# A change to a kernel

A Trainium2 kernel in raw Bass. Each change is traced through the code before it is run; then its result is given, and at the end why.

## The inputs

From the reference program:

~~~python
D_MODEL = 1024
BATCH = 1
SEQ = 512
DEPTH = 1
POOL_WINDOWS = (2, 4, 8, 16)
POOL_GROUPS = len(POOL_WINDOWS)
POOL_WIDTH = D_MODEL // 2
POOL_GW = POOL_WIDTH // POOL_GROUPS
N_HEADS = 16
HEAD_DIM = 64
N_KV_GROUPS = 2
HPG = N_HEADS // N_KV_GROUPS
NSA_WIDTH = N_HEADS * HEAD_DIM
KV_WIDTH = N_KV_GROUPS * HEAD_DIM
CMP_LEN = 32
CMP_STRIDE = 16
CMP_HIDDEN = 256
SEL_BLOCK = 64
N_SEL = 16
WINDOW = 512
Q_BLOCK = 64
SEL_BONUS = 1e4
NEG_INF = -1e30
ROPE_THETA = 10000.0
D_FF = 4 * D_MODEL
RMS_EPS = 1e-6
IN_SIZES = (POOL_WIDTH, NSA_WIDTH, KV_WIDTH, KV_WIDTH, KV_WIDTH, KV_WIDTH, KV_WIDTH, KV_WIDTH, 3 * N_HEADS, 2 * D_MODEL)
N_IN = sum(IN_SIZES)
IN_SPLITS = tuple(int(v) for v in np.cumsum(IN_SIZES)[:-1])
N_FOX_HEADS = 8
N_SB_HEADS = 8
FOX_WIDTH = N_FOX_HEADS * HEAD_DIM
SB_WIDTH = N_SB_HEADS * HEAD_DIM
N_GROUPS = 4
EXPERTS_PER_GROUP = 4
N_EXPERTS = N_GROUPS * EXPERTS_PER_GROUP
TOP_K_EXPERTS = 2
D_FF_EXPERT = D_MODEL // 2
Q_BLOCK_2 = 128
N_MOD = 6
def setup_inputs(seed=0):
    out = dict(first_inputs(seed))
    for name, value in second_inputs(seed + 1).items():
        if name != "x":
            out[name + "_2"] = value
    return out
def setup_inputs(seed=0):
    import zlib
    import numpy as np
    out = dict(_drawn_inputs(seed))
    spreads = {}
    factors = {'pe_k': 8.0,
     'pe_v': 2.815,
     'ada_b_2': 3.143,
     'norm1_g_2': 8.0,
     'b_forget_2': 8.0,
     'norm2_g_2': 4.841,
     'router_group_b_2': 64.0,
     'router_expert_b_2': 8.0,
     'final_g_2': 7.649}
    for name, (base, spread) in spreads.items():
        noise = np.random.default_rng([zlib.crc32(name.encode()), seed]).standard_normal(out[name].shape)
        drawn = base * np.exp(spread * noise) if base else spread * noise
        out[name] = jnp.asarray(drawn.astype(out[name].dtype))
    for name, factor in factors.items():
        out[name] = (out[name] * factor).astype(out[name].dtype)
    return out
~~~

## The kernel

This version passes the check below. Parts that the changes do not touch are left out, as marked.

~~~python
from contextlib import ExitStack
import numpy as np
import concourse.bass as bass
from concourse import mybir
F32 = mybir.dt.float32
F32R = mybir.dt.float32r
BF16 = mybir.dt.bfloat16
I32 = mybir.dt.int32
U32 = mybir.dt.uint32
ALU = mybir.AluOpType
ACT = mybir.ActivationFunctionType
AX = mybir.AxisListType.X
# ... lines 13 to 32 left out
    def up(self, *keys):
        self.n += self.step
        for k in keys:
            self.at[k] = self.n
        return self.sem, self.step
# ... lines 38 to 54 left out
class Psum:
    def __init__(self, aps):
        self.aps, self.bank, self.prev = aps, {}, {}
# ... lines 58 to 60 left out
    def take(self, key, banks):
# ... lines 62 to 65 left out
        return self.aps[i]
    def __getitem__(self, key):
        return self.aps[self.bank[key]]
# ... lines 69 to 122 left out
def build_program(nc, t, ctx):
    def sb(name, shape, dt=F32):
        return ctx.enter_context(nc.sbuf_tensor(name, shape, dt))
    def mark(name, step=1):
        m = Mark(ctx.enter_context(nc.semaphore(name)), step)
        marks.append(m)
        return m
# ... lines 130 to 138 left out
    PB = sb("PB", [128, 2, 1280])
# ... lines 140 to 156 left out
    small = sb("small", [128, 64])
    RT = sb("RT", [128, 704])
# ... lines 159 to 165 left out
    SLOTS = sb("SLOTS", [128, NUNIT, 2], U32)
    EXI = sb("EXI", [1, 8], I32)
    SLOT1 = sb("SLOT1", [128, 1], U32)
    SLOT23 = sb("SLOT23", [128, 2], U32)
    ps = Psum([ctx.enter_context(nc.psum_tensor(f"ps{i}", [128, 512], F32))[:, :] for i in range(8)])
    P = mark("pe_done")
    HI = mark("act_weights_hi")
    A = mark("act_done")
    LOV = mark("dve_weights_lo")
    V = mark("dve_done")
    LOP = mark("pool_weights_lo")
    G = mark("pool_done")
    XL = [mark(f"x_landed{i}", 16) for i in range(4)]
    LD = {n: mark(f"landed_{n}", 16) for n in (
        "vecs", "onesf", "identf", "rotT", "tab", "sltm", "maskb", "maskz", "maskt", "pe2", "mcb", "cw2",
        "ctb", "wp", "ict", "mod", "modt", "adab", "nf", "fb0", "fb1", "fb2", "fb3", "rw", "rk", "io", "src", "none", "g2r", "g2b", "gfb", "shr", "shb")}
    NONE = mark("slot_table_cleared", 16)
    ZERO = mark("last_unit_rows_cleared", 16)
    LAST = [mark(f"all_rows_landed{i}", 16) for i in range(4)]
    AGAIN = mark("out_stored_again", 16)
    SCAT = mark("slot_table_written", 16)
    SLOT = mark("slot_table_landed", 16)
    HST = mark("token_rows_stored", 16)
    XS = [mark(f"unit_rows_landed{i}", 16) for i in range(2)]
    XS3 = mark("fourth_unit_rows_landed", 16)
    YS = [mark(f"unit_rows_stored{i}", 16) for i in range(2)]
    XE = [mark(f"extra_rows_landed{i}", 16) for i in range(2)]
# ... lines 193 to 198 stand in the diff
    raws += [flat(M[:, 2 * j:2 * j + 2, :]) for j in range(4)] + [flat(PC[:, 2:4, :]), TB[:, 2, 0:1024]]
    NWIDE = NRAW + 14
    raws += [PB[:, 0, 0:1024], PB[:, 1, 0:1024], TB[:, 0, 0:1024], TB[:, 1, 0:1024]]
    NADA = len(raws) - NWIDE
    WCS = [NRAW + j for j in (0, 1, 4, 5, 6, 10, 12)] + [len(raws)]
    raws += [flat(PC[:, 0:2, :])]
    ring_of = {"w_c": 2, "ada": 1}
    before = [sum(p[0] not in ring_of for p in plan[:n]) for n in range(moe0 + 1)]
    wide = [NWIDE - 1, NWIDE - 2] + list(range(NRAW, NRAW + 7)) + [(before[moe0] + i) % NRAW for i in range(NRAW)]
    wide += [NRAW + 8, NRAW + 9, NRAW + 7, NRAW + 10, NRAW + 11]
    LANDED = [mark(f"raw_landed{i}", 16) for i in range(len(raws))]
    slot, raw_prev, held = {}, {}, {}
    spl, spl_prev, sheld, lo_by = {}, {}, {}, {}
    for n, (name, u, kind) in enumerate(plan):
        if n >= moe0:
            r = wide[(n - moe0) % NWIDE]
        else:
            r = WCS[u] if name == "w_c" else NWIDE + u % NADA if name == "ada" else before[n] % NRAW
        slot[n] = r
        raw_prev[n], held[r] = held.get(r), None if name == "w_c" else n
        if kind == "split":
            k = len(spl)
            spl[n], lo_by[n] = k % NSPL, "dve" if k in (0, 1, 2) else "pool"
            if n >= moe0:
                lo_by[n] = "dve"
            spl_prev[n], sheld[k % NSPL] = sheld.get(k % NSPL), n
    LOADS, SPLITS = [[] for _ in plan], [[] for _ in plan]
# ... lines 226 to 251 left out
    def hi_half(act, n):
# ... lines 253 to 255 left out
        act.activation(RS[:, spl[n], 0, :], raws[slot[n]], ACT.Copy).then_inc(*HI.up(n))
    def lo_half(eng, n, mark):
        s = spl[n]
        eng.wait_ge(*HI(n))
        if n == GATES:
            r, h = (a.rearrange("p (k c) -> p k c", c=128) for a in (raws[slot[n]], RS[:, s, 0, :]))
            eng.tensor_tensor(h[:, :, 64:112], r[:, :, 0:48], hif(h[:, :, 0:48]), ALU.subtract).then_inc(*mark.up(n))
            return
        eng.tensor_tensor(RS[:, s, 1, :], raws[slot[n]], hif(RS[:, s, 0, :]), ALU.subtract).then_inc(*mark.up(n))
# ... lines 265 to 276 left out
    NR = small[:, 32:56]
# ... lines 278 to 283 left out
    MZ = M[:, 7, :]
    PN = [[PB[:, 0, :], PB[:, 1, :]], [TB[:, 2, :], flat(M[:, 4:7, :])[:, 0:1280]]]
    F2 = PB[:, 0, 0:1024].rearrange("p (g n) -> p g n", g=2)
    FP = (PB[:, 1, 0:992], TB[:, 0, 0:992])
    CW2 = TB[:, 2, 0:384].rearrange("p (c n) -> p c n", c=2)
    CTB = TB[:, 2, 384:508]
    MCB = RAW2[:, 2, 0:128]
    HID, HTF = TB[:, 1, 0:256], TB[:, 1, 256:512]
    HT = [TB[:, 1, 256:512].rearrange("p (c n) -> p c n", c=2)[:, :, 64 * kv:64 * kv + 62] for kv in range(2)]
    T0, T1 = TB[:, 1, 512:574], TB[:, 1, 576:638]
    SCQ = [RAW2[:, 3, 0:512], RAW2[:, 3, 512:1024]]
    SCW = [RAW2[:, 7, 0:512], RAW2[:, 7, 512:1024]]
    SCS = [RAW2[:, 2, 128:160], RAW2[:, 2, 160:192]]
    gts = GTS.rearrange("p (i h b) -> p i h b", i=4, b=3)
    mcb = MCB.rearrange("p (i n) -> p i n", i=4)
    UU, UA, UB, UC = PB[:, 0, 0:512], PB[:, 0, 512:1024], PB[:, 1, 0:512], PB[:, 1, 512:1024]
    WP, ICT = TB[:, 0, 0:512], TB[:, 1, 0:64]
    CA = small[:, 8:16]
    ACC = [flat(M[:, 2 * j:2 * j + 2, :]) for j in range(4)] + [flat(PC[:, 2 * j:2 * j + 2, :]) for j in range(2)]
    MROW = [TAB[:, 0, :], TAB[:, 1, :], VV[:, 0, :]]
    MT = flat(VBK[:, :, :])[0:48, 0:128]
    ADB = RT[:, 512:560]
    QP = PC
    KP = [M[:, k, :] for k in range(4)] + [RAW2[:, 2 + k // 2, 512 * (k % 2):512 * (k % 2) + 512] for k in range(4)]
    VA = [VV[:, 0, :], VV[:, 1, :], TAB[:, 0, :], TAB[:, 1, :]]
    IB = [[M[:, 3, 384:512], M[:, 2, 256:512], M[:, 3, 0:384], M[:, 7, :]],
          [M[:, 1, 384:512], M[:, 2, 0:256], M[:, 1, 0:384], M[:, 0, :]]]
# ... lines 311 to 316 stand in the diff
    LG = RT[:, 560:640]
    WK = RT[:, 640:648].rearrange("p (k i) -> p k i", k=2)
    PICK = [[TMP[:, j, 128 * i:128 * i + 128] for i in range(4)] for j in (0, 3)]
    XIN1 = flat(VV[:, :, :])
    HROWS = [PB[:, 0, 0:1024], PB[:, 1, 0:1024], TB[:, 0, 0:1024], TB[:, 1, 0:1024]]
    XIN, YOUT = [PB[:, 0, 0:1024], PB[:, 1, 0:1024]], [TB[:, 0, 0:1024], TB[:, 1, 0:1024]]
    XH = [RH[:, :, 0:2, :], RH[:, :, 2:4, :]]
    AH = [RH[:, :, 4, :], RH[:, :, 5, :]]
    GU = [PC[:, 0, :], PC[:, 1, :]]
    PICKS = TMP[:, 0, :].rearrange("p (i n) -> p i n", i=4)
    PICKL = [TMP[:, 3, 256 * j:256 * j + 256].bitcast(BF16).rearrange("p (i n) -> p i n", i=4) for j in range(2)]
    TKB = MB[:, 64:72]
    IO4 = IO.unsqueeze(1).broadcast_to([128, 4, 128])
    PICKT = flat(VBK[:, :, :])
    OX = [[flat(PC[:, 0:2, :]), flat(PC[:, 2:4, :])], [flat(TMP[:, 0:2, :]), flat(TMP[:, 2:4, :])],
          [PB[:, 0, 0:1024], PB[:, 1, 0:1024]], [TB[:, 0, 0:1024], TB[:, 1, 0:1024]]]
    down14 = [raws[slot[IDX["w_down", (14, c)]]] for c in range(4)]
    OB = [down14[0:2], [flat(TMP[:, 0:2, :]), flat(TMP[:, 2:4, :])], down14[2:4], [PB[:, 0, 0:1024], PB[:, 1, 0:1024]]]
    GM_VECS = lambda base, k: vecs[:, base + k:base + k + 1]
    FIN = {i: QKV[i - 1:i] if i > 8 else QKV[{4: 0, 5: 1, 6: 3, 7: 5, 8: 6}[i]:{4: 1, 5: 3, 6: 5, 7: 6, 8: 8}[i]]
           for i in range(4, 14)}
    RB = (0, 1, 2, 3, 4, 5, 6)
    RG, at = {}, 0
    for name, w in (("gm", 4), ("gh", 16), ("gm2", 4), ("em", 64), ("es", 16), ("m1", 4), ("o1", 16), ("m1b", 4),
                    ("e2", 16), ("m2", 4), ("o2", 16), ("m2b", 4), ("o12", 16), ("oe0", 64), ("oe1", 64), ("rank", 80), ("xe", 16),
                    ("xa", 16), ("xi", 16), ("base", 16), ("vl", 64), ("pos", 8), ("ej", 8), ("cj", 112), ("mm", 64), ("gx", 16),
                    ("gs", 4), ("ex", 4), ("no0", 4), ("r0", 4), ("no1", 4), ("r1", 4), ("tk", 4), ("s0", 4), ("s1", 4), ("r15", 4), ("w15", 4), ("w15b", 4), ("no2", 4)):
        RG[name] = TMP[:, 1:3, :].rearrange("p a n -> p (a n)")[:, at:at + w]
        at += w
    for name in ("gh", "es", "o1", "e2", "o2", "o12", "gx"):
        RG[name] = RG[name].rearrange("p (i n) -> p i n", n=4)
    CMP_STEPS = {"soft": {20: 2, 25: 3}, "scores": {11: 0, 13: 1, 17: 2, 22: 3},
                 "turn": {12: 0, 14: 1, 18: 2, 23: 3}, "back": {15: 0, 17: 1, 21: 2, 26: 3}}
    def compressed(slot, **steps):
        for name in ("back", "turn", "soft", "scores"):
            if name in steps and slot in CMP_STEPS[name]:
                steps[name](CMP_STEPS[name][slot])
    def extra_units(eng, body):
# ... lines 355 to 360 stand in the diff
    def tensor(pe):
        ps.restart()
        def take(key, banks=ALL8):
            b = ps.take(key, banks)
            if ps.prev[key] is not None:
                pe.wait_ge(*freed(ps.prev[key]))
            return b
        def dense(name, u, R, k0, K, ready=None, banks=ALL8, between=()):
            n = IDX[name, u]
            s = spl[n]
            pe.wait_ge(*HI(n))
            for m in range(8 // K):
                key = (name, (8 // K) * u + m)
                b = take(key, banks)
                for k in range(K):
                    if k in between:
                        between[k]()
                    c = (m * K + k) * 128
                    wh, wl = RS[:, s, 0, c:c + 128], RS[:, s, 1, c:c + 128]
                    xh, xl = R[:, 0, k0 + k, :], R[:, 1, k0 + k, :]
                    if ready is not None and m == 0:
                        pe.wait_ge(*ready(k))
                    pe.matmul(b[:, :], wh, xh, start=(k == 0), stop=False)
                    pe.matmul(b[:, :], wh, xl, start=False, stop=False)
                    if m == 0 and k == 0:
                        pe.wait_ge(*lo(n))
                    last = pe.matmul(b[:, :], wl, xh, start=False, stop=(k == K - 1))
# ... lines 388 to 568 left out
        def nsa_scores(s):
# ... lines 570 to 574 left out
            for i in (3, 2, 0, 1):
                x, o = NBK[i]
                w = 128 * (i + 1)
                for a in range(2):
                    b = ps["ns", s, a, x] if o else take(("ns", s, a, x), ring(s))
                    h = slice(64 * a, 64 * a + 64)
# ... lines 581 to 629 left out
        for _ in range(14):
            pe.matmul(ps.aps[7][:, 0:128], M[:, 0, 0:128], M[:, 0, 0:128], start=True, stop=True)
# ... lines 632 to 755 left out
        def pair_scores(n):
# ... lines 757 to 759 left out
            for both in ((3, 2), (0, 1)):
                for i in both:
                    x, o = NBK[i]
                    for a in range(2):
                        b = ps["pk", n, a, x] if o else take(("pk", n, a, x), RB)
                        h = slice(64 * a, 64 * a + 64)
# ... lines 766 to 964 left out
        def up(u, name, bi):
            d = XH[u % 2]
            b = take((name, u), (bi,))
            for c in range(4):
                if u == 0 and name == "w_up":
                    if c == 1:
                        slot_list("list23", 2, 3)
                    elif c == 2:
                        prep(1)
                n = IDX[name, (u, c)]
                s = spl[n]
                pe.wait_ge(*HI(n))
                for kk in range(2):
                    k = 2 * c + kk
                    if k in (0, 4) and name == "w_gate":
                        pe.wait_ge(*V(("xh", u, k // 4)))
                    xh, xlo = (d[:, x, k // 4, 128 * (k % 4):128 * (k % 4) + 128] for x in (0, 1))
                    wh, wl = (RS[:, s, x, 512 * kk:512 * kk + 512] for x in (0, 1))
                    pe.matmul(b[:, :], xh, wh, start=(k == 0), stop=False)
                    pe.matmul(b[:, :], xlo, wh, start=False, stop=False)
                    if kk == 0:
                        pe.wait_ge(*lo(n))
                    last = pe.matmul(b[:, :], xh, wl, start=False, stop=(k == 7))
                last.then_inc(*P.up(("fed", n), (name, u)))
# ... lines 989 to 1065 left out
    def scalar(act):
        def evict(key, out, func=ACT.Copy, rows=slice(0, 128), cols=slice(0, 512), also=(), **kw):
# ... lines 1068 to 1071 left out
        def spread_root(key):
            act.wait_ge(*P(key))
            act.activation(RST, ps[key], ACT.Sqrt, bias=small[:, 0:1], scale=1.0 / D).then_inc(*A.up(("ev", key)))
        def root(key, col, src=None):
            act.wait_ge(*P(key))
            act.activation(NR[:, col:col + 4], ps[key][:, 0:4], ACT.Sqrt, bias=small[:, 0:1], scale=1.0 / D).then_inc(
# ... lines 1078 to 1080 left out
        act.activation(small[:, 24:25], small[:, 1:2], ACT.Copy).then_inc(*A.up("table"))
        act.wait_ge(*LD["vecs"](0))
        for k in range(8):
            if k % 2 == 0:
                act.wait_ge(*XL[k // 2](0))
            act.activation(RH[:, 0, k, :], X[:, k, :], ACT.Copy, scale=GM_VECS(VG_MIX, k)).then_inc(*A.up(("h", k)))
            if k in (1, 7):
                hi_half(act, k // 7)
        def rope_turn(u):
# ... lines 1090 to 1092 left out
            for r in range(0, 128, 32):
                f = r ^ 32
                act.activation(TMP[r:r + 32, 2 + u % 2, :], ps["w_qkv", u][f:f + 32, :], ACT.Copy,
                               scale=(0.125 if u < 8 else 1.0) * (1 if r & 32 else -1)).then_inc(
                    *A.up(("turned_halves", u), ("ev", ("w_qkv", u))))
        def fin(u):
# ... lines 1099 to 1102 left out
            elif pend[0] in (8, 9):
                act.wait_ge(*V(("k", pend[0])))
                for p in range(2):
                    act.activation(Kd[64 * p:64 * p + 64, pend[0] - 8, 1, :], Kd[64 - 64 * p:128 - 64 * p, pend[0] - 8, 0, :],
                                   ACT.Copy).then_inc(*A.up(("k", pend[0])))
            pend[0] = u
            if u == 14:
                act.wait_ge(*P(("w_qkv", 14)))
                act.activation(TMP[0:48, 2, :], ps["w_qkv", 14][64:112, :], ACT.Copy).then_inc(*A.up("glo"))
# ... lines 1112 to 1125 left out
        def nsa_weights(n):
            for a in range(2):
                for i in (3, 2, 0, 1):
# ... lines 1129 to 1131 left out
                    act.activation(pd, pd, ACT.Exp, bias=mx, scale=-1.0, accum_out=sm).then_inc(*A.up(("nex", n, a, i)))
        def nsa_scale(n, a):
            act.wait_ge(*V(("nwt", n, a)))
            pd = PN[n % 2][a][:, OFF[3]:OFF[3] + 512]
            act.activation(pd, pd, ACT.Copy, scale=stat[:, 2, 2 * (n % 2) + a, 3:4]).then_inc(*A.up(("npt", n, a)))
# ... lines 1137 to 1140 left out
        for i, u in enumerate(QKV):
# ... lines 1142 to 1160 left out
            if i == 7:
                act.wait_ge(*V("scz2"))
                for kv in range(2):
                    r = slice(64 * kv, 64 * kv + 62)
                    evict("ch", HID[r, :], ACT.Gelu_apprx_tanh, r, slice(0, 256), ["hid"])
# ... lines 1166 to 1172 left out
        for n in range(18):
# ... lines 1174 to 1179 left out
            for a in range(2):
                if 0 < n < 16:
                    nsa_scale(n, a)
                if 1 <= n <= 16:
                    evict(("ntp", n - 1, a, 2), TB[:, a, 1024:1280], cols=slice(0, 256))
                if a == 0 and n >= 3 and n % 2 == 1:
                    k = n // 2 - 1
                    act.wait_ge(*P(("npv", n - 2)))
                    act.activation(RA[:, 0, k, :], ps["o", k], ACT.Copy).then_inc(*A.up(("oh", k)))
# ... lines 1189 to 1197 left out
        def scaled_y(u):
            evict(("yp", u), PC[:, u, :], scale=GM_VECS(V_PS, u))
# ... lines 1200 to 1212 left out
        for u in range(4):
            act.wait_ge(*A(("ev", ("yp", u))))
            act.activation(RA[:, 0, u, :], PC[:, u, :], ACT.Copy).then_inc(*A.up(("yh", u)))
        def merged_hi(k, tag):
            act.wait_ge(*G((tag + "sum", k)))
            act.activation(RH[:, 0, k, :], M[:, k, :], ACT.Copy).then_inc(*A.up((tag, k)))
# ... lines 1219 to 1229 left out
        for m in range(8):
# ... lines 1231 to 1241 left out
            act.activation(RA[:, 0, m, :], X[:, m, :], ACT.Copy, scale=GM_VECS(VG_MLP, m)).then_inc(*A.up(("ha", m)))
        act.dma_start(ADB, t["adab"]).then_inc(*LD["adab"].up(0))
        act.activation(CA, vecs[:, V_C:V_C + 8], ACT.Sigmoid).then_inc(*A.up("ca"))
        for f in range(4):
            for m in range(8):
                splits_act(act, IDX["w_ff1", 8 * f + m])
                if f == m == 0:
                    act.wait_ge(*P(("rms", 2)))
                    act.activation(RST, ps["rms", 2], ACT.Identity, bias=small[:, 0:1], scale=1.0 / D).then_inc(
# ... lines 1251 to 1253 left out
                    act.activation(gsc[:, 24:32], gsc[:, 24:32], ACT.Sqrt, bias=small[:, 0:1]).then_inc(*A.up("gqr"))
# ... lines 1255 to 1264 left out
                act.activation(RH[:, 0, m, :], TMP[:, 2 + i, :], ACT.Copy).then_inc(*A.up(("fh", 8 * f + m)))
# ... lines 1266 to 1274 left out
            for m in range(8):
# ... lines 1276 to 1280 left out
                if f == 3:
                    act.wait_ge(*V(("ev", ("w_ff2", 24 + m))))
                    if m == 0:
# ... lines 1284 to 1286 left out
                        square("sq4a", 0, SQ2, scale=gsc[:, 24:25])
                    else:
                        if m >= 3:
                            act.wait_ge(*V(("sq4", m - 2)))
                        square("sq4a", m, TMP[:, 2 + m % 2, :], scale=gsc[:, 24 + m:25 + m])
# ... lines 1292 to 1295 left out
        act.activation(NR[:, 4:8], ps["rms", 4][:, 0:4], ACT.Sqrt, bias=small[:, 3:4], scale=1.0 / D).then_inc(
# ... lines 1297 to 1309 left out
        def pair_weights(n):
            if n >= 4:
                for x, o, w in SEGS:
                    for a in range(2):
# ... lines 1314 to 1317 left out
                        act.activation(b, b, ACT.Sigmoid, scale=-1.0).then_inc(*A.up(("pex", n, a, x)))
                return
            for a in range(2):
                for i in (3, 2, 0, 1):
# ... lines 1322 to 1324 left out
                    act.activation(pd, pd, ACT.Exp, bias=mx, scale=-1.0, accum_out=sm).then_inc(*A.up(("pex", n, a, i)))
        def pair_scale(n):
            for a in range(2):
                act.wait_ge(*V(("prc", n, a)))
                pd = PN[n % 2][a][:, OFP[3]:OFP[3] + 512]
                act.activation(pd, pd, ACT.Copy, scale=stat[:, 2, 2 * (n % 2) + a, 3:4]).then_inc(*A.up(("ppt", n, a)))
        def pair_narrow(n):
            for a in range(2):
                evict(("ptp", n, a, 2), TB[:, a, 1024:1280], cols=slice(0, 256))
        def pair_done(n):
            act.wait_ge(*P(("ppv", n)))
            act.activation(RA[:, 0, n, :], ps["po", n], ACT.Copy).then_inc(*A.up(("poh", n)))
        for u in range(3):
            projected("w2_qa", u, QP[:, u, :], scale=0.125)
# ... lines 1339 to 1341 left out
        evict(("w2_fa", 0), TMP[0:8, 0, :], ACT.Identity, slice(0, 8), bias=small[0:8, 27:28], also=["fy"])
# ... lines 1343 to 1345 left out
        act.activation(TMP[0:8, 1, :], TMP[0:8, 1, :], ACT.Exp, scale=-1.0).then_inc(*A.up("fexp"))
        act.wait_ge(*A("fexp"))
        act.activation(TMP[0:8, 1, :], TMP[0:8, 1, :], ACT.Ln, bias=small[0:8, 1:2]).then_inc(*A.up("fln"))
        evict(("w2_qa", 3), QP[:, 3, :], scale=0.125)
# ... lines 1350 to 1362 left out
        evict(("w2_qb", 0), QP[:, 0, :], scale=0.125)
# ... lines 1364 to 1366 left out
        projected("w2_qb", 1, QP[:, 1, :], scale=0.125)
# ... lines 1368 to 1372 left out
        evict(("w2_qb", 2), QP[:, 2, :], scale=0.125)
        pair_done(1)
        pair_narrow(2)
        projected("w2_qb", 3, QP[:, 3, :], scale=0.125)
# ... lines 1377 to 1435 left out
        for m in range(8):
            splits_act(act, IDX["w2_out", m])
            if m == 7:
                act.activation(small[:, 24:25], small[:, 1:2], ACT.Sqrt).then_inc(*A.up("root1"))
            elif m == 6:
                act.wait_ge(*G("sh"))
                act.activation(SH[0:96], SH[0:96], ACT.Copy, scale=1.0 / 32).then_inc(*A.up("sh_part"))
                act.wait_ge(*A("sh_part"))
                act.activation(SHIFTS, SH[0:96], ACT.Copy).then_inc(*A.up("shifts"))
# ... lines 1445 to 1453 left out
            act.activation(M[:, m, :], X[:, m, :], ACT.Copy, scale=gsc[:, 8 + m:9 + m]).then_inc(*A.up(("xg", m)))
# ... lines 1455 to 1464 left out
        act.activation(STACK[:, :, 0:3:2, :], NR[:, 0:4].unsqueeze(2).unsqueeze(3).broadcast_to([128, 4, 2, 32]), ACT.Copy).then_inc(
            *A.up("stack"))
        evict("roots", ROOTS, rows=slice(0, 96))
        act.wait_ge(*V(("rr", ("rms", 5))))
        for hf in range(2):
            for i in range(4):
                evict(("hr", i, hf), HROWS[i][:, 512 * hf:512 * hf + 512], scale=NRQ[:, i:i + 1], also=[("row", i, hf)])
                if hf == 1:
                    act.wait_ge(*A(("row", i, 1)))
                    act.dma_start(t["hs"][128 * i:128 * i + 128, :], HROWS[i]).then_inc(*HST.up("all"))
        hi_half(act, EARLY)
        def rows_hi(u, hf):
            act.wait_ge(*P(("xt", u, hf)))
            act.activation(XH[u % 2][:, 0, hf, :], ps["xt", u, hf], ACT.Copy).then_inc(*A.up(("xh", u, hf)))
# ... lines 1479 to 1492 left out
                if between and c == between[0]:
                    between[1](between[2])
        def turned(u):
            if u >= 2:
                act.wait_ge(*P(("dn", u - 2, 1)))
            act.wait_ge(*P(("at", u)))
            act.activation(AH[u % 2][:, 0, :], ps["at", u], ACT.Copy).then_inc(*A.up(("ah", u)))
        def experts(u0, u1):
            prep(u0)
            for u in range(u0, u1):
                if u == u1 - 1:
                    tiles("w_down", u - 1)
                tiles("w_gate", u)
                if u >= 2:
                    act.wait_ge(*P(("at", u - 2)))
                evict(("w_gate", u), GU[u % 2], ACT.Silu)
                if u == u0 + 1:
                    turned(u0)
                if u > 1 and u < u1 - 1:
                    prep(u + 1)
                tiles("w_up", u, None if u else (1, prep, 1))
                if u0 < u < u1 - 1:
                    tiles("w_down", u - 1, (2, prep, 2) if u == 1 else (1, turned, u) if u == u1 - 2 else None)
                if u > u0 and u != u1 - 2:
                    turned(u)
                if u == 9:
# ... lines 1519 to 1525 stand in the diff
            act.activation(O[i][1], O[i][0], ACT.Square, accum_out=ss).then_inc(*A.up((tag + "q1", i)))
            act.wait_ge(*A((tag + "q1", i)))
            act.activation(ss, ss, ACT.Sqrt, bias=small[:, 0:1], scale=1.0 / D).then_inc(*A.up((tag + "fin", i)))
# ... lines 1529 to 1538 stand in the diff
                squares(i, OX, "again_")
        extra_units(act, again)
    def vector(dve):
        def tt(out, a, b, op, *keys):
            dve.tensor_tensor(out, a, b, op).then_inc(*V.up(*keys))
        def after(*keys):
            for k in keys:
                dve.wait_ge(*V(k))
        def row_root(key, out=NR[:, 0:4]):
            dve.wait_ge(*A(("ev", key)))
            dve.reciprocal(out, NR[:, 0:4]).then_inc(*V.up(("rr", key)))
        def spread_inverse(key):
            dve.wait_ge(*A(("ev", key)))
            dve.reciprocal(RST, RST).then_inc(*V.up(("rr", key)))
        dve.memset(M[:, 0, 0:128], 0.0).then_inc(*V.up("idle"))
        dve.memset(small[:, 0:1], EPS).then_inc(*V.up("eps"))
        dve.memset(small[:, 1:2], 1.0).then_inc(*V.up("const"))
        dve.memset(small[:, 2:3], 0.0).then_inc(*V.up("const0"))
        dve.memset(small[:, 3:4], EPS * EPS).then_inc(*V.up("eps2"))
        for k in range(8):
            dve.wait_ge(*A(("h", k)))
            dve.scalar_tensor_tensor(RH[:, 1, k, :], X[:, k, :], GM_VECS(VG_MIX, k), hif(RH[:, 0, k, :]), ALU.mult,
                                     ALU.subtract).then_inc(*V.up(("h", k)))
            if k == 1:
                lo_half(dve, 0, LOV)
        lo_half(dve, 1, LOV)
        dve.memset(KCZ[:, :, :], 0.0).then_inc(*V.up("kcz0"))
# ... lines 1566 to 1587 left out
        def gate_sums():
            r = slice(0, 48)
# ... lines 1590 to 1594 left out
        def blocks(u):
# ... lines 1596 to 1602 left out
            for g in range(2):
                h = slice(64 * g, 64 * g + 64)
# ... lines 1605 to 1656 left out
        def compress_rot():
# ... lines 1658 to 1662 left out
            for g in range(2):
                for p in range(2):
                    h = slice(64 * p, 64 * p + 64)
# ... lines 1666 to 1700 left out
        def nsa_shift(n):
# ... lines 1702 to 1706 left out
            for i in (3, 2, 0, 1):
                x, o = NBK[i]
                w = 128 * (i + 1)
                for a in range(2):
                    dve.wait_ge(*P(("nsc", n, a, 0 if i == 2 else i)))
                    dve.tensor_tensor_reduce(out=PN[n % 2][a][:, OFF[i]:OFF[i] + w], in0=ps["ns", n, a, x][:, o:o + w],
                                             in1=MZ[:, 512 - w:512], scale=-1.0, scalar=3e38, op0=ALU.add, op1=ALU.min,
# ... lines 1714 to 1725 left out
            dve.tensor_copy(TB[:, a, 512 * x:512 * x + 512], ps[key]).then_inc(*V.up(("ev", key)))
# ... lines 1727 to 1902 left out
        for f in range(4):
            for m in range(8):
# ... lines 1905 to 1922 left out
                if f and m == 2:
                    dve.wait_ge(*P(("ada", f - 1)))
                    for c in range(4):
                        r = slice(32 * c, 32 * c + 1)
                        dve.tensor_copy(MROW[f - 1][r, :], ps["ada", f - 1][r, :]).then_inc(
                            *V.up(("mrow", f - 1, c), ("ev", ("ada", f - 1))))
            if f == 3:
# ... lines 1930 to 1933 left out
                dve.scalar_tensor_tensor(gsc[:, 0:8], modt[:, 8:16], small[:, 1:2], vecs[:, VG1:VG1 + 8], ALU.add,
                                         ALU.mult).then_inc(*V.up("g1s"))
                dve.scalar_tensor_tensor(gsc[:, 8:16], modt[:, 32:40], small[:, 1:2], vecs[:, VG2:VG2 + 8], ALU.add,
# ... lines 1937 to 1975 left out
        tt(small[0:32, 26:27], ps["shift_logits"][0:32, 0:1], vecs[0:32, V_BF + 1:V_BF + 2], ALU.add, "rc")
        tt(small[0:8, 27:28], ps["shift_logits"][0:8, 1:2], vecs[0:8, V_BF:V_BF + 1], ALU.add, "fb",
           ("ev", "shift_logits"))
        after("rc")
        dve.tensor_scalar(RD, identf[0:32, 0:32], small[0:32, 26:27], None, ALU.mult).then_inc(*V.up("rd"))
# ... lines 1981 to 1985 left out
        def pair_shift(n):
            for i in (3, 2, 0, 1):
                x, o = NBK[i]
                w = 128 * (i + 1)
                for a in range(2):
# ... lines 1991 to 1996 left out
                    dve.tensor_tensor_reduce(out=PN[n % 2][a][:, OFP[i]:OFP[i] + w], in0=ps["pk", n, a, x][:, o:o + w],
                                             in1=TMP[:, 2 * (n % 2) + a, 0:w], scale=-1.0, scalar=3e38, op0=ALU.add,
# ... lines 1999 to 2004 left out
        def pair_left(n):
            for i in (3, 2, 0, 1):
                x, o = NBK[i]
                w = 128 * (i + 1)
                for a in range(2):
# ... lines 2010 to 2012 left out
                    dve.tensor_tensor_scan(IB[a][i][:, ::-1], ps["pk", n, a, x][:, o:o + w][:, ::-1],
                                           small[:, 2:3].broadcast_to([128, w]), 1.0, ALU.mult, ALU.add).then_inc(
# ... lines 2015 to 2018 left out
            dve.tensor_copy(TB[:, a, 512 * x:512 * x + 512], ps[key]).then_inc(*V.up(("ev", key)))
# ... lines 2020 to 2030 left out
                dve.tensor_copy(VA[i], ps[name, i]).then_inc(*V.up(("ev", (name, i))))
# ... lines 2032 to 2106 left out
        for m in range(8):
# ... lines 2108 to 2118 left out
            elif m == 7:
                dve.wait_ge(*A(("sq5a", 7)))
                dve.wait_ge(*G(("sq5", 6)))
                for j in range(2):
                    h = slice(256 * j, 256 * j + 256)
# ... lines 2124 to 2243 left out
        dve.reciprocal(WK[:, 0, :], RG["gs"]).then_inc(*chain("wk0"))
        rtt(WK[:, 1, :], WK[:, 0, :], RG["ex"], ALU.mult, "wk")
# ... lines 2246 to 2272 left out
        def finish_rows(u):
            if u == 0:
                dve.wait_ge(*HST("all"))
# ... lines 2276 to 2297 left out
                if u > 1 and not last:
                    prep(u + 1)
                for c in range(4):
                    if last and c == 3:
                        activated(u)
                    splits_dve(dve, IDX["w_up", (u, c)])
                    if u == 0 and c == 1:
                        third_list()
                        prep(1)
                if not last:
                    activated(u)
                if u0 < u < u1 - 1:
                    tiles("w_down", u - 1, (2, prep, 2) if u == 1 else (1, turned, u) if u == u1 - 2 else None)
                if u > u0 and u != u1 - 2:
                    turned(u)
                if u0 < u < u1 - 1:
                    finish_rows(u - 1)
            tiles("w_down", u1 - 1)
        def activated(u):
            dve.wait_ge(*A(("ev", ("w_gate", u))))
            dve.wait_ge(*P(("w_up", u)))
            tt(GU[u % 2], GU[u % 2], ps["w_up", u], ALU.mult, ("ev", ("w_up", u)), ("gu", u))
        experts(0, 16)
        def last_root(i, tag):
            ss = small[:, 16 + i:17 + i]
            dve.wait_ge(*A((tag + "fin", i)))
            dve.reciprocal(ss, ss).then_inc(*V.up((tag + "q3", i)))
# ... lines 2325 to 2358 stand in the diff
            experts(16, NUNIT)
            finish_rows(NUNIT - 1)
            for i in range(4):
                A_, B_ = OX[i]
                dve.wait_ge(*LAST[i](1))
                for hf in range(2):
                    h = slice(512 * hf, 512 * hf + 512)
                    dve.wait_ge(*P(("xr", i, hf)))
                    dve.scalar_tensor_tensor(A_[:, h], A_[:, h], WK[:, 0, i:i + 1], ps["xr", i, hf], ALU.mult,
                                             ALU.add).then_inc(*V.up(("again_y1", i)))
                after(("again_y1", i))
                dve.scalar_tensor_tensor(A_, B_, WK[:, 1, i:i + 1], A_, ALU.mult, ALU.add).then_inc(*V.up(("again_y2", i)))
            for i in range(4):
                last_root(i, "again_")
                for hf in range(2):
                    result(i, hf, OX, "again_")
        extra_units(dve, again)
    def gpsimd(pool):
        def tt(out, a, b, op, *keys):
            pool.tensor_tensor(out, a, b, op).then_inc(*G.up(*keys))
        pool.wait_ge(*LOV(1))
        for dst, src, ld in ((identb[:, :], identf[:, :], "identf"), (maskb[:, :], PC[:, 2, 0:128], "maskb"),
                             (maskt[:, :], PC[:, 2, 128:256], "maskt"), (trib[:, :], sltm[:, :], "sltm"),
                             (onesb[:, :], onesf[:, :], "onesf")):
            pool.wait_ge(*LD[ld](0))
            pool.tensor_copy(dst, src).then_inc(*G.up("masks"))
        def fin(u):
# ... lines 2386 to 2533 left out
        pool.wait_ge(*NONE("all"))
        pool.wait_ge(*V("pos"))
        for j in range(8):
            if j == 1:
                pool.wait_ge(*V("list"))
                pool.wait_ge(*HST("all"))
                pool.indirect_dma_start(XIN1, None, t["hs"], bass.IndirectOffsetOnAxis(ap=SLOT1[:, 0:1], axis=0)).then_inc(*XS[1].up(1))
            pool.indirect_dma_start(t["tab_slots"], bass.IndirectOffsetOnAxis(ap=POS[:, j:j + 1], axis=0),
                                    SRC[:, 2 * j:2 * j + 2], None).then_inc(*SCAT.up("all"))
# ... lines 2543 to 2546 left out
        pool.wait_ge(*SCAT("all"))
        pool.dma_start(flat(SLOTS[:, :, :]), t["tab_slots"].rearrange("(p u) c -> p (u c)", p=128)).then_inc(*SLOT.up("all"))
        pool.wait_ge(*SLOT("all"))
# ... lines 2550 to 2557 left out
        def clear_last():
# ... lines 2559 to 2561 left out
            pool.indirect_dma_start(t["ys"], bass.IndirectOffsetOnAxis(ap=SLOTS[:, 15, 1:2], axis=0), XIN1, None,
                                    bounds_check=2 * S - 1, oob_is_err=False).then_inc(*ZERO.up("all"))
        def shares_of_last():
            pool.wait_ge(*V("in15"))
            pool.wait_ge(*V("wk"))
            tt(RG["r15"], RG["s0"], RG["s1"], ALU.add, "f15")
            pool.wait_ge(*G("f15"))
            pool.tensor_scalar(RG["r15"], RG["r15"], 1e6, -1e6, ALU.mult, ALU.add).then_inc(*G.up("n15"))
            pool.wait_ge(*G("n15"))
            tt(RG["r15"], RG["r15"], RG["rank"][:, 15:64:16], ALU.add, "r15")
            tt(RG["w15"], RG["s0"], WK[:, 0, :], ALU.mult, "w15a")
            tt(RG["w15b"], RG["s1"], WK[:, 1, :], ALU.mult, "w15b")
            pool.wait_ge(*G("w15b"))
            tt(RG["w15"], RG["w15"], RG["w15b"], ALU.add, "w15")
            pool.wait_ge(*G("w15"))
            for i in range(4):
                pool.tensor_scalar(PICK[1][i], IO, RG["r15"][:, i:i + 1], RG["w15"][:, i:i + 1], ALU.is_equal,
                                   ALU.mult).then_inc(*G.up("pick15"))
        def experts(u0, u1):
            first = max(u0, 2)
            if u0:
                load_x(first)
                load_x(first + 1)
            else:
                clear_last()
            for u in range(u0, u1):
                if u == 6:
                    shares_of_last()
                if first + 2 + u - u0 < u1:
                    load_x(first + 2 + u - u0)
# ... lines 2592 to 2597 stand in the diff
        extra_units(pool, again)
    def sync(sp):
        def late(n):
            name, (u, c), _ = plan[n]
            j = u - 16
            if j not in unit_of:
                unit_of[j] = sp.value_load(EXI[0:1, j:j + 1], min_val=0, max_val=15)
            return t[name][bass.ds(unit_of[j], 1), c, :, :].rearrange("a p n -> (a p) n")
        def load(n):
            name, u, _ = plan[n]
            r, before = slot[n], raw_prev[n]
            if name == "w_c":
                if r == NRAW + 12:
                    sp.wait_ge(*G("masks"))
            elif before is None and r >= NWIDE:
                sp.wait_ge(*P(("yp", 3)))
            elif before is None and r >= NRAW:
                if r < NRAW + 7:
                    sp.wait_ge(*P(("w2_sb", 7)))
                elif r == NRAW + 7:
                    sp.wait_ge(*XS[1](1))
                elif r < NRAW + 10:
                    sp.wait_ge(*P(("hr", 3, 0)))
                elif r < NRAW + 12:
                    sp.wait_ge(*XS[1](1))
                else:
                    sp.wait_ge(*P(("ppv", 7)))
            elif before is not None and plan[before][0] == "ada":
                sp.wait_ge(*V(("ada", plan[before][1])))
            elif before is not None and plan[before][2] == "raw":
                sp.wait_ge(*P(("fed", before)))
            elif before is not None:
                sp.wait_ge(*lo(before))
# ... lines 2631 to 2636 left out
            sp.dma_start(raws[r], src).then_inc(*LANDED[r].up(n))
# ... lines 2638 to 2641 left out
        def const(name, dst):
            sp.dma_start(dst, t[name]).then_inc(*LD[name].up(0))
        unit_of = {}
        for i in range(4):
            sp.dma_start(X[:, 2 * i:2 * i + 2, :], t["xT"][:, 2 * i:2 * i + 2, :]).then_inc(*XL[i].up(0))
# ... lines 2647 to 2658 left out
        def forget_rows(n):
            for a in range(2):
                f = 2 * (n % 2) + a
                if n >= 2:
                    sp.wait_ge(*V(("pmx", n - 2, a, 1)))
                sp.dma_start(TMP[:, f, :], t["nf"][2 * n + a:2 * n + a + 1, :].broadcast_to([128, 512])).then_inc(
                    *LD[f"fb{f}"].up(n))
        for n in range(first_ff, moe0):
            loads(plan[n][:2])
            if plan[n][:2] == ("w_ff1", 31):
                const("src", SRC[:, :])
                const("none", SLOTS[:, :, :])
                sp.wait_ge(*LD["none"](0))
                sp.dma_start(t["tab_slots"].rearrange("(p u) c -> p (u c)", p=128), flat(SLOTS[:, :, :])).then_inc(
                    *NONE.up("all"))
            elif plan[n][:2] == ("w2_ka", 0):
                sp.wait_ge(*V("fscan"))
                sp.dma_start(t["nf"], TMP[0:8, 3, :]).then_inc(*LD["nf"].up(0))
            elif plan[n][:2] == ("w2_ka", 1):
                sp.wait_ge(*LD["nf"](0))
                forget_rows(0)
                forget_rows(1)
            elif plan[n][:2] == ("w2_ka", 3):
                forget_rows(2)
            elif plan[n][:2] == ("w2_qb", 0):
                forget_rows(3)
        for n in range(moe0, always):
            loads(plan[n][:2])
            if plan[n][:2] == ("w_gate", (5, 0)):
                sp.wait_ge(*ZERO("all"))
                sp.dma_start(GF, t["final_g"].rearrange("(o n) -> o n", o=1).broadcast_to([128, 1024])).then_inc(
                    *LD["gfb"].up(0))
        def rows_of_tokens(O, landed):
            for i in range(4):
                for kk in range(2):
# ... lines 2694 to 2700 stand in the diff
                    sp.dma_start(t["out"][0, 128 * i:128 * i + 128, h], O[i][1][:, h]).then_inc(*stored.up("all"))
        for c in range(4):
            sp.wait_ge(*lo(IDX["w_down", (14, c)]))
        sp.wait_ge(*P(("xt", 15, 1)))
        sp.wait_ge(*A(("ev", "pick_t")))
        for u in (13, 14):
            sp.wait_ge(*YS[u % 2](u))
        rows_of_tokens(OB, GAT)
        results(OB, "", OUT)
        def again():
            for n in range(always, len(plan)):
                loads(plan[n][:2])
            for u in range(NUNIT - 2, NUNIT):
                sp.wait_ge(*XE[u % 2](u))
                sp.wait_ge(*YE[u % 2](u))
            sp.wait_ge(*YS[1](15))
            for m in LANDED:
                sp.wait_ge(m.sem, m.n)
            sp.wait_ge(*V(("y", NUNIT - 1)))
            rows_of_tokens(OX, LAST)
            results(OX, "again_", AGAIN)
# ... lines 2722 to 2727 stand in the diff
    for m in marks:
        m.counting, m.n = False, 0
    block = ctx.enter_context(nc.Block())
    block.sync(sync)
    block.tensor(tensor)
    block.scalar(scalar)
    block.vector(vector)
    block.gpsimd(gpsimd)
def tiles(w, pad=0):
    w = np.asarray(w)
    if pad:
        w = np.concatenate([w, np.zeros((w.shape[0], pad), w.dtype)], axis=1)
    K, N = w.shape[0] // 128, w.shape[1] // 128
    per = 8 // K
    a = w.reshape(K, 128, N // per, per, 128).transpose(2, 1, 3, 0, 4)
    return np.ascontiguousarray(a).reshape(N // per, 128, 1024)
def rows(w):
    w = np.asarray(w)
    K = w.shape[0] // 256
    return np.ascontiguousarray(w.reshape(K, 2, 128, 512).transpose(0, 2, 1, 3)).reshape(K, 128, 1024)
def cols(v, n):
    return np.asarray(v).reshape(n, 128).T
def constants():
    f = np.float32
    c = {}
    c["identf"] = np.eye(128, dtype=f)
    r = np.zeros((128, 128), f)
# ... lines 2755 to 2868 left out
~~~

## The check

Each version is built for the chip and then run in the instruction-level simulator with its race detector on. The run must end, and the outputs must be finite and agree with the reference within bounds. A version can fail by a data race, a semaphore race, a deadlock, NaN or inf, wrong values, a read of memory that it has not written, or a refusal by the build. The simulator fills memory that was never written with NaN and refuses most reads of bytes that still belong to an earlier tile.

## Change 1, to the kernel above

~~~diff
--- before.py
+++ after.py
@@ -193,6 +193,7 @@
     YE = [mark(f"extra_rows_stored{i}", 16) for i in range(2)]
     GAT = [mark(f"token_rows_landed{i}", 16) for i in range(4)]
     OUT = mark("out_stored", 16)
+    OUTA = mark("first_block_stored", 16)
     plan, moe0, always = make_plan(t)
     IDX = {(name, u): n for n, (name, u, _) in enumerate(plan)}
     raws = [RAW[:, i, :] for i in range(NRAW)] + [RAW2[:, i, :] for i in range(8)]
@@ -311,6 +312,7 @@
     FAW, FAS = TB[:, 2, 0:256], M[:, 7, :]
     RW, RK, IO = flat(VBK[:, :, :])[:, 0:256], flat(KCZ[:, :, :])[:, 0:96], flat(VBK[:, :, :])[:, 256:384]
     SUM4 = RK[:, 64:84]
+    GFP = (ps.aps[0][:, :], ps.aps[1][:, :])
     G2, GF, G2B = flat(TAB[:, :, :]), flat(VV[:, :, :]), flat(TMP[:, 2:4, :])
     SH, SHB = flat(VV[:, :, :]), flat(PC[:, 0:2, :])
     RD, RBW = KCZ[0:32, 3, 0:32], PE2[:, 0:20]
@@ -355,6 +357,7 @@
         eng.wait_ge(*V("exi"))
         with eng.If(eng.value_load(EXI[0:1, 7:8], min_val=0, max_val=7) > 0):
             eng.wait_ge(*OUT("all"))
+            eng.wait_ge(*OUTA("all"))
             body()
         with eng.Else():
             eng.nop()
@@ -1519,7 +1522,6 @@
                     evict("pick_t", PICKT)
             tiles("w_down", u1 - 1)
         experts(0, 16)
-        act.activation(small[:, 24:25], small[:, 1:2], ACT.Sqrt).then_inc(*A.up("root0"))
         def squares(i, O, tag):
             ss = small[:, 16 + i:17 + i]
             act.wait_ge(*V((tag + "y2", i)))
@@ -1529,10 +1531,25 @@
         def share(i):
             act.wait_ge(*GAT[i](1))
             act.activation(OB[i][0], OB[i][0], ACT.Copy, scale=WK[:, 0, i:i + 1]).then_inc(*A.up(("y0", i)))
-        for i in range(4):
+        for i in range(3):
             share(i)
-        for i in range(4):
-            squares(i, OB, "")
+        act.activation(small[:, 24:25], small[:, 1:2], ACT.Sqrt).then_inc(*A.up("root0"))
+        share(3)
+        act.activation(OB[3][1], OB[3][1], ACT.Copy, scale=WK[:, 1, 3:4]).then_inc(*A.up("other_of_3"))
+        act.wait_ge(*LD["gfb"](0))
+        for hf in range(2):
+            act.wait_ge(*V(("ev", ("z", 0, hf))))
+            act.activation(GFP[hf], GF[:, 512 * hf:512 * hf + 512], ACT.Copy).then_inc(*A.up(("gfp", hf)))
+        squares(0, OB, "")
+        squares(1, OB, "")
+        act.wait_ge(*V(("q3", 0)))
+        act.activation(OB[0][1], OB[0][0], ACT.Copy, scale=small[:, 16:17]).then_inc(*A.up("normed_of_0"))
+        squares(2, OB, "")
+        squares(3, OB, "")
+        for hf in range(2):
+            h = slice(512 * hf, 512 * hf + 512)
+            act.wait_ge(*G(("o", 0, hf)))
+            act.dma_start(t["out"][0, 0:128, h], OB[0][1][:, h]).then_inc(*OUTA.up("all"))
         def again():
             experts(16, NUNIT)
             for i in range(4):
@@ -2325,34 +2342,40 @@
         def result(i, hf, O, tag):
             h = slice(512 * hf, 512 * hf + 512)
             after((tag + "q3", i))
-            dve.scalar_tensor_tensor(O[i][1][:, h], O[i][0][:, h], small[:, 16 + i:17 + i], GF[:, h], ALU.mult,
+            if tag == "":
+                dve.wait_ge(*A(("gfp", hf)))
+            g = GFP[hf] if tag == "" else GF[:, h]
+            dve.scalar_tensor_tensor(O[i][1][:, h], O[i][0][:, h], small[:, 16 + i:17 + i], g, ALU.mult,
                                      ALU.mult).then_inc(*V.up((tag + "o", i, hf)))
         def others(i):
             dve.wait_ge(*A(("y0", i)))
             dve.scalar_tensor_tensor(OB[i][0], OB[i][1], WK[:, 1, i:i + 1], OB[i][0], ALU.mult, ALU.add).then_inc(
                 *V.up(("y1", i)))
         dve.wait_ge(*LD["gfb"](0))
-        others(0)
-        others(1)
+        for i in range(3):
+            others(i)
         finish_rows(15)
-        others(2)
         def last_rows(i, hf):
             h = slice(512 * hf, 512 * hf + 512)
-            after(("y1", i))
+            if i == 3:
+                dve.wait_ge(*G("y1_of_3"))
+            else:
+                after(("y1", i))
             dve.wait_ge(*P(("z", i, hf)))
             tt(OB[i][0][:, h], OB[i][0][:, h], ps["z", i, hf], ALU.add, ("y2", i), ("ev", ("z", i, hf)))
-        for i in range(4):
+        for i in range(2):
             for hf in range(2):
                 last_rows(i, hf)
-                if i == 0 and hf == 1:
-                    others(3)
-                if i >= 2:
-                    result(i - 2, hf, OB, "")
-            if i >= 1:
-                last_root(i - 1, "")
+        last_rows(2, 0)
+        last_root(0, "")
+        last_rows(2, 1)
+        last_root(1, "")
+        for hf in range(2):
+            result(1, hf, OB, "")
+        for hf in range(2):
+            last_rows(3, hf)
         for i in (2, 3):
-            if i == 3:
-                last_root(i, "")
+            last_root(i, "")
             for hf in range(2):
                 result(i, hf, OB, "")
         def again():
@@ -2592,6 +2615,12 @@
                 if u != 15:
                     store(u)
         experts(0, 16)
+        pool.wait_ge(*A("other_of_3"))
+        tt(OB[3][0], OB[3][0], OB[3][1], ALU.add, "y1_of_3")
+        pool.wait_ge(*A("normed_of_0"))
+        for hf in range(2):
+            h = slice(512 * hf, 512 * hf + 512)
+            tt(OB[0][1][:, h], OB[0][1][:, h], GF[:, h], ALU.mult, ("o", 0, hf))
         def again():
             store(15)
             experts(16, NUNIT)
@@ -2694,7 +2723,7 @@
                     r = 512 * kk + 128 * i
                     sp.dma_start(O[i][kk], t["ys"][r:r + 128, :]).then_inc(*landed[i].up(kk))
         def results(O, tag, stored):
-            for i in range(4):
+            for i in range(0 if tag else 1, 4):
                 for hf in range(2):
                     h = slice(512 * hf, 512 * hf + 512)
                     sp.wait_ge(*V((tag + "o", i, hf)))
@@ -2722,6 +2751,7 @@
             sp.wait_ge(*AGAIN("all"))
         extra_units(sp, again)
         sp.wait_ge(*OUT("all"))
+        sp.wait_ge(*OUTA("all"))
     engines = ((tensor, "tensor"), (scalar, "scalar"), (vector, "vector"), (gpsimd, "gpsimd"), (sync, "sync"))
     for body, _ in engines:
         body(Dry())
~~~

### Trace

1. The hunks in order.
 - `OUTA` is a new DMA semaphore, step 16.
 - `GFP` names PSUM banks 0 and 1, each [128, 512] F32.
 - `extra_units` gains an `OUTA` wait.
 - Scalar: `root0` moves behind three shares. `other_of_3`, two `gfp` copies, `normed_of_0` and two stores of rows 0 to 127 are added.
 - Vector: `others` runs for 0..2, `result` reads `GFP`, block 0 loses its `result`, and block 3 waits on G.
 - Gpsimd: an add on `OB[3]` and two multiplies on `OB[0][1]`.
 - Sync: `results` starts at block 1 in the main path, and a final `OUTA` wait is added.

2. `OUTA` counts. Only Scalar increments it: two stores, 16 each, under key "all", so the key ends at 32. The waits ask for 32. The Trainium skill's DMA page says only the full increment means that all data landed, and 32 is the full total of both stores. `OUT` now receives six stores, 96 in all; its key is computed from those same `stored.up("all")` calls in the dry pass. No intermediate value is waited on.

3. Does raising `others(2)` above `finish_rows(15)` close a cycle? `others(2)` waits `y0` of 2, which waits `GAT[2](1)`, value 32 after both kk DMAs. `rows_of_tokens` has no wait inside its loops, so block 2 needs the same conditions as blocks 0 and 1: `lo` of `w_down` 14, `xt` 15, `pick_t`, and `YS` for 13 and 14. `others(0)` and `others(1)` already stood before `finish_rows(15)` with those conditions, and none names unit 15's output rows. No edge to `finish_rows(15)` appears.

4. Scalar and Vector by hand.
 - Scalar does shares 0, 1, 2, `root0`, share 3 and `other_of_3`, then waits `gfb` and `("ev", ("z", 0, 0))`.
 - Vector does others 0, 1, 2, `finish_rows(15)`, then `last_rows(0, 0)`, which needs `y1` of 0 and P's `z`, nothing later on Scalar. That releases `gfp` 0, and `last_rows(0, 1)` releases `gfp` 1.
 - `squares(0)` runs on `y2` of 0, which is set at its hf 1 increment.
 - Vector goes on through block 1 and `last_rows(2, 0)`, then `last_root(0)` waits `fin` 0. Scalar supplies it before blocking on anything later, and `squares(1)` needs only `y2` of 1, already past.
 - Scalar then waits `q3` of 0, and Vector gives it after `fin` 0.
 - Vector's `last_root(1)` waits `fin` 1, which precedes that `q3` wait on Scalar.
 - `squares(2)` follows `last_rows(2, 1)`.
 - The last trip: `last_rows(3, hf)` waits `y1_of_3`, `squares(3)` follows `y2` of 3, then `last_root(2)` and `last_root(3)` take `fin` 2 and `fin` 3.
 - The order is acyclic.

5. Block 3's sum. Scalar scales `OB[3][0]` in `share(3)` after `GAT[3](1)`, so both halves have landed. It then scales `OB[3][1]` in place by `WK[:, 1, 3:4]`. Gpsimd waits `A("other_of_3")`, a later count on the strict FIFO Scalar queue, so both are done. It adds into `OB[3][0]`, and Vector waits `dve.wait_ge(*G("y1_of_3"))`. The product sum matches the old fused expression. Does `squares(3)`, which dumps into `OB[3][1]`, overtake Gpsimd's read? It waits `y2` of 3, behind `y1_of_3`; ordered.

6. Block 0's result. The square dump into `OB[0][1]` is fenced by the wait on `q1` inside `squares`. `normed_of_0` rewrites it after `q3` of 0 with the reciprocal in `small[:, 16:17]`. `OB[0][0]` was final at `y2` of 0. Gpsimd waits `A("normed_of_0")` and multiplies by `GF`. It has no `gfb` wait of its own, but Scalar's `act.wait_ge(*LD["gfb"](0))` precedes `normed_of_0`, so the landing is ordered transitively. Both operands and the output are SBUF, so Gpsimd never touches PSUM. The multiplies are elementwise over equal partitions, so no core reads another core's share. Each store waits `G(("o", 0, hf))`.

7. Does a removed wait lose anything? `result` for block 0 is gone from Vector, and sync starts at i = 1, so no V key `("o", 0, hf)` is awaited in the main path; in the repeated path the tag is "again_" and the range starts at 0, matching `result(i, hf, OX, "again_")` over four blocks. `result(1, hf)` waits `q3` of 1. `OB[1][1]`'s old reader, `others(1)`, lies before `y2` of 1. Nothing is left unfenced.

8. `GFP` operands. Scalar writes F32 into PSUM, a 4-byte dtype; each half is 512 F32 = 2048 bytes, one bank. Vector's `scalar_tensor_tensor` has `O[i][0]` in SBUF and `g` in PSUM: one PSUM tensor input, allowed. `dve.wait_ge(*A(("gfp", hf)))` precedes every read, so the bank is written first.

9. Do banks 0 and 1 still hold something live when Scalar writes them? The `z` keys are eight (i 0..3, hf 0..1), one per bank if each has its own. The lines of the Tensor queue that take them are left out, so the assignment of `("z", 0, hf)` to bank hf cannot be read. The wait on `("ev", ("z", 0, hf))` is exactly what frees bank hf under that assignment. In that case, while Scalar writes bank 0, Vector may read `z` (0, 1) in bank 1 and the PE may write banks 2 to 7: all distinct banks, so the collision rule on the PSUM page is met. A different assignment would make this a race; no printed line shows one.

10. After the last read of `GFP`, who reuses the banks? Only `again`. Every engine enters it after `OUT("all")`, and the stores of blocks 1 to 3 come after each `("o", i, hf)`, hence after every `GFP` read. Rows 0 to 127 of `out` and `OB[0]`, which lies in raw slots, are reused only after `OUTA("all")`. Sync's repeated loads and stores sit behind the same wait.

11. Table placement: `root0` is a Sqrt before `share(3)`; Copy is among the cheap functions the skill's ScalarE page puts in every set, and Square is in the old path after the same Sqrt. The values do not change.

12. Weighing. Counts, ordering and operand legality all close on printed lines. The riskiest new access is Scalar's write of banks 0 and 1; it is guarded by `act.wait_ge(*V(("ev", ("z", 0, hf))))`, with the bank numbering unseen. The forecast is that the version passes; if it fails, a conflict on those banks would be the first fault.

Verdict before the run: it passes the check (chance of passing: 80 in 100).

### Result

The version passed the check. It also gave the right result on a Trainium2 chip.

## Why change 1 passed

A near version failed with a semaphore race:

~~~text
SemaphoreRace: SP (I-18207) waits for semaphore $167 out_stored >= 96, which can be met by SP (I-940) (incremented it to 16), SP (I-942) (incremented it to 32), SP (I-944) (incremented it to 48), Activation (I-13747) (incremented it to 64), SP (I-946) (incremented it to 80), Activation (I-13749) (incremented it to 96) and also by SP (I-944) (incremented it to 48), Activation (I-13747) (incremented it to 64), SP (I-946) (incremented it to 80), Activation (I-13749) (incremented it to 96), SP (I-948) (incremented it to 112), SP (I-950) (incremented it to 128): on hardware the wait may pass after either.
~~~

From that version to this one:

~~~diff
--- before.py
+++ after.py
@@ -194,4 +194,5 @@
     GAT = [mark(f"token_rows_landed{i}", 16) for i in range(4)]
     OUT = mark("out_stored", 16)
+    OUTA = mark("first_block_stored", 16)
     plan, moe0, always = make_plan(t)
     IDX = {(name, u): n for n, (name, u, _) in enumerate(plan)}
@@ -357,4 +358,5 @@
         with eng.If(eng.value_load(EXI[0:1, 7:8], min_val=0, max_val=7) > 0):
             eng.wait_ge(*OUT("all"))
+            eng.wait_ge(*OUTA("all"))
             body()
         with eng.Else():
@@ -1548,5 +1550,5 @@
             h = slice(512 * hf, 512 * hf + 512)
             act.wait_ge(*G(("o", 0, hf)))
-            act.dma_start(t["out"][0, 0:128, h], OB[0][1][:, h]).then_inc(*OUT.up("all"))
+            act.dma_start(t["out"][0, 0:128, h], OB[0][1][:, h]).then_inc(*OUTA.up("all"))
         def again():
             experts(16, NUNIT)
@@ -2750,4 +2752,5 @@
         extra_units(sp, again)
         sp.wait_ge(*OUT("all"))
+        sp.wait_ge(*OUTA("all"))
     engines = ((tensor, "tensor"), (scalar, "scalar"), (vector, "vector"), (gpsimd, "gpsimd"), (sync, "sync"))
     for body, _ in engines:
~~~

The place that could most easily have broken is the end of `out`'s stores, now split between two queues: Scalar issues two and sync six, each adding 16. The line that keeps it right is `OUTA = mark("first_block_stored", 16)`. With it, only sync raises `OUT` (6 × 16 = 96) and only Scalar raises `OUTA` (2 × 16 = 32), so each wait asks for its semaphore's full total.

In the near version Scalar's stores used `OUT.up("all")`. Eight stores then reach 128, yet the message shows a wait for 96 that Activation's and SP's increments can meet in different combinations. SP I-948 and I-950 can still be open when it passes. The printed `up` rewrites `self.at[k]` at each call. After the reset of `m.n` and with `block.sync` emitted first, sync's six stores likely give that 96 (the `counting` lines are left out). The blamed wait is likely the final `sp.wait_ge(*OUT("all"))`.

The rule comes from the message and the Trainium skill's DMA page: with DMAs in flight on one semaphore and no order between them, a smaller count does not tell which have landed. The kernel before the change was safe because sync alone raised `OUT`, to its full 8 × 16 = 128. The near version on a chip: not run.

The trace in hindsight. The forecast was right. Step 2 decided it: `OUTA` is raised by Scalar alone to 32 and `OUT` by sync alone to 96, both full totals. One clause there is false: the `OUT` key is "computed from those same `stored.up("all")` calls in the dry pass". The printed `up` writes the key again on emission, and the near version's wait of 96, against a dry total of 128, shows it; here both give 96.

Step 9 rested on left-out lines for the banks of `("z", 0, hf)`, and the wait in step 3 on the unseen body of `finish_rows`. The clean simulator run closes both for the simulator, and the chip run gave the right result.

To carry over. When some DMA stores move to another issuing engine, check that every wait asks for the total over all engines, or that each increment it does not count is ordered after the wait or after the increments it counts; a count recomputed per engine can fall short.
